# A change to a kernel

A Trainium2 kernel in Tile. Each change is traced through the code before it is run; then its result is given, and at the end why.

## The inputs

From the reference program:

~~~python
D_MODEL = 1024
BATCH = 1
SEQ = 256
DEPTH = 2
DEC_BATCH = 8
DEC_SEQ = 16
PAST_LEN = 512
CHUNK = 64
Q_BLOCK = 128
N_EVEN = (DEPTH + 1) // 2
N_ODD = DEPTH // 2
EPS = 1e-6
SB_HEADS = 8
SB_HEAD_DIM = 64
SB_WIDTH = SB_HEADS * SB_HEAD_DIM
SB_SCALE = 1.0 / math.sqrt(SB_HEAD_DIM)
CONV_DIM = D_MODEL // 2
CONV_W = 3
SGU_CHUNK = 128
SGU_GROUPS = 4
SGU_DIM = D_MODEL // 2
SGU_GROUP_DIM = SGU_DIM // SGU_GROUPS
MLA_HEADS = 8
Q_LORA = 384
KV_LORA = 256
NOPE_DIM = 64
ROPE_DIM = 32
V_DIM = 64
ROPE_THETA = 10000.0
MLA_SCALE = 1.0 / math.sqrt(NOPE_DIM + ROPE_DIM)
D_FF = 4 * D_MODEL
EVEN_SPLITS = (SB_WIDTH, 2 * SB_WIDTH, 3 * SB_WIDTH, 3 * SB_WIDTH + CONV_DIM, 3 * SB_WIDTH + 2 * CONV_DIM)
EVEN_IN = 3 * SB_WIDTH + 3 * CONV_DIM
EVEN_MIX = SB_WIDTH + CONV_DIM
ODD_SPLITS = (SGU_DIM, 2 * SGU_DIM, 2 * SGU_DIM + Q_LORA, 2 * SGU_DIM + Q_LORA + KV_LORA)
ODD_IN = 2 * SGU_DIM + Q_LORA + KV_LORA + ROPE_DIM
ODD_MIX = SGU_DIM + MLA_HEADS * V_DIM
~~~

The reference program's inputs, by name, type and shape:

~~~text
x_prompt: float32 [1, 256, 1024]
x_sample: float32 [8, 16, 1024]
cache_sb_k: float32 [1, 8, 512, 8, 64]
cache_sb_v: float32 [1, 8, 512, 8, 64]
state_conv: float32 [1, 8, 2, 512]
cache_mla_ckv: float32 [1, 8, 512, 256]
cache_mla_kpe: float32 [1, 8, 512, 32]
mix_pre_g: float32 [2, 1024]
mix_post_g: float32 [2, 1024]
ffn_pre_g: float32 [2, 1024]
ffn_post_g: float32 [2, 1024]
even_w_in: float32 [1, 1024, 3072]
even_w_conv: float32 [1, 3, 512]
even_w_out: float32 [1, 1024, 1024]
odd_w_in: float32 [1, 1024, 1696]
sgu_ln_g: float32 [1, 512]
sgu_ln_b: float32 [1, 512]
sgu_w_s: float32 [1, 4, 128, 128]
sgu_b_s: float32 [1, 4, 128]
mla_q_norm_g: float32 [1, 384]
mla_kv_norm_g: float32 [1, 256]
mla_w_uq: float32 [1, 384, 768]
mla_w_uk: float32 [1, 8, 64, 256]
mla_w_uv: float32 [1, 8, 256, 64]
odd_w_out: float32 [1, 1024, 1024]
ffn_w_up: float32 [2, 1024, 4096]
ffn_w_down: float32 [2, 4096, 1024]
~~~

## The kernel

This version passes the check below. Parts that the changes do not touch are left out, as marked.

~~~python
from contextlib import ExitStack
import numpy as np
import concourse.bass as bass
import concourse.tile as tile
from concourse import mybir
from concourse._compat import with_exitstack
F32 = mybir.dt.float32
F32R = mybir.dt.float32r
AF = mybir.ActivationFunctionType
ALU = mybir.AluOpType
AX = mybir.AxisListType
P = 128
D = 1024
KT = D // P
TP, NB, TS = 256, 8, 16
TOK = TP + NB * TS
NT = TOK // P
PAST = 512
EPS = 1e-6
H = 8
NPAIR = H // 2
MLA_SCALE = 1.0 / float(np.sqrt(96.0))
FF_HALF = 16
BIG = -float(2.0 ** 100)
G_MIX_PRE, G_MIX_POST, G_FFN_PRE, G_FFN_POST = 0, 2, 4, 6
SM_CONV, SM_QG, SM_KVG, SM_N = 64, 76, 79, 81
@with_exitstack
def encoder_step_kernel(ctx: ExitStack, tc: tile.TileContext, a):
    nc = tc.nc
    mm, act, vec, pool = nc.tensor.matmul, nc.scalar.activation, nc.vector, nc.gpsimd
    tt, stt = nc.vector.tensor_tensor, nc.vector.scalar_tensor_tensor
    const = ctx.enter_context(tc.tile_pool(name="const", bufs=1))
    res = ctx.enter_context(tc.tile_pool(name="res", bufs=1))
    ring = ctx.enter_context(tc.tile_pool(name="ring", bufs=4))
    wk = ctx.enter_context(tc.tile_pool(name="wk", bufs=1))
    ps = ctx.enter_context(tc.tile_pool(name="ps", bufs=1, space=bass.MemoryType.PSUM))
    nc.scalar.preload_act_table_set("natural_log_exp_and_others")
    def psum(tag):
        return ps.tile([P, 512], F32, name="ps_" + tag, tag=tag, bufs={"mm": 4, "at": 2, "aux": 2}[tag])
    wide = {"on": False, "n": 0}
    def psum_dense():
        tag = "mm"
        if wide["on"]:
            tag = "mm" if wide["n"] % 6 < 4 else "at"
            wide["n"] += 1
        return psum(tag)
    def load(name, dst):
        nc.sync.dma_start(out=dst, in_=a[name])
        return dst
    x = [res.tile([P, TOK], F32, name=f"x{k}") for k in range(KT)]
    XS = {}
    def new_xs():
        XS["h"] = [res.tile([P, TOK], F32R, name=f"xh{k}") for k in range(KT)]
        XS["l"] = [res.tile([P, TOK], F32R, name=f"xl{k}") for k in range(KT)]
    def xs(k):
        return XS["h"][k], XS["l"][k]
    small = load("small", const.tile([P, SM_N], F32, name="small"))
    for k in range(KT):
        nc.sync.dma_start(out=x[k], in_=a["x"][:, k, :])
    ident = load("ident", const.tile([P, P], F32, name="ident"))
    trin = load("trin", const.tile([P, P], F32, name="trin"))
    sel = load("sel", const.tile([P, 64], F32, name="sel"))
    parm = load("parm", const.tile([P, P], F32, name="parm"))
    ones = const.tile([P, 512], F32, name="ones")
    vec.memset(ones, 1.0)
    nones = const.tile([P, P], F32, name="nones")
    vec.memset(nones, -1.0)
    pones = ones[:, :P]
    epst = const.tile([P, 1], F32, name="epst")
    vec.memset(epst, EPS)
    identr = const.tile([P, P], F32R, name="identr")
    vec.tensor_copy(identr, ident)
    def gain(i, k):
        return small[:, i * KT + k:i * KT + k + 1]
    def split_into(hi, lo, src):
        nc.scalar.copy(hi, src)
        tt(out=lo, in0=src, in1=hi.bitcast(F32), op=ALU.subtract)
    def chunk(src):
        n = src.shape[-1]
        raw = ring.tile([P, 1024], F32, name="raw")
        nc.sync.dma_start(out=raw[:, :n], in_=src)
        hi = ring.tile([P, 1024], F32R, name="whi")
        lo = ring.tile([P, 1024], F32R, name="wlo")
        split_into(hi[:, :n], lo[:, :n], raw[:, :n])
        return hi, lo
    def mm3(out, w, x_, start, stop):
        mm(out, w[0], x_[0], start=start, stop=False)
        mm(out, w[0], x_[1], start=False, stop=False)
        mm(out, w[1], x_[0], start=False, stop=stop)
    def cut(pair, sl):
        return pair[0][:, sl], pair[1][:, sl]
    def rsqrt(out, src, n):
        act(out=out, in_=src, func=AF.Ln, scale=1.0 / n, bias=epst)
        act(out=out, in_=out, func=AF.Exp, scale=-0.5)
    def rstd_tokens(t, n):
        pt = psum("aux")
        for c in range(NT):
            mm(pt[:, c:c + 1], t[:, c * P:(c + 1) * P], ones[:, 0:1], start=True, stop=True)
        r = wk.tile([P, NT], F32, name="r_tok")
        rsqrt(r, pt[:, :NT], n)
        return r
    def rstd_bcast(tiles, n, name):
        pt = psum("aux")
        for j, t in enumerate(tiles):
            mm(pt[:, :TOK], pones, t, start=(j == 0), stop=(j == len(tiles) - 1))
        r = wk.tile([P, TOK], F32, name=name, tag="rpost" if name == "rkb" else name)
        rsqrt(r, pt[:, :TOK], n)
        return r
    def square_acc(acc, src, first):
        if first:
            act(out=acc, in_=src, func=AF.Square)
            return
        sq = wk.tile([P, TOK], F32, name="sq", tag="t15", bufs=3)
        act(out=sq, in_=src, func=AF.Square)
        pool.tensor_tensor(out=acc, in0=acc, in1=sq, op=ALU.add)
    class OutNorm:
        def __init__(self):
            self.acc = wk.tile([P, TOK], F32, name="acc")
            self.last = None
        def put(self, m, src):
            if m < KT - 1:
                square_acc(self.acc, src, m == 0)
            else:
                self.last = wk.tile([P, TOK], F32, name="sql", tag="t15", bufs=3)
                act(out=self.last, in_=src, func=AF.Square)
        def rstd(self):
            return rstd_bcast([self.acc, self.last], D, "rpost")
    def norms(nrm, o, g_post, g_pre):
        r = nrm.rstd() if nrm else None
        if g_pre is not None:
            new_xs()
            acc = wk.tile([P, TOK], F32, name="acc")
        for k in range(KT):
            if nrm:
                t = wk.tile([P, TOK], F32, name="pn_t", tag="t15", bufs=3)
                stt(out=t, in0=o[k], scalar=gain(g_post, k), in1=r, op0=ALU.mult, op1=ALU.mult)
                eng = pool if k % 2 and k > 1 else vec
                eng.tensor_tensor(out=x[k], in0=x[k], in1=t, op=ALU.add)
            if g_pre is None:
                nc.sync.dma_start(out=a["o_y"][:, k, :], in_=x[k])
                continue
            h, l = xs(k)
            act(out=h, in_=x[k], func=AF.Copy, scale=gain(g_pre, k))
            stt(out=l, in0=x[k], scalar=gain(g_pre, k), in1=h.bitcast(F32), op0=ALU.mult, op1=ALU.subtract)
            square_acc(acc, x[k], k == 0)
        return acc if g_pre is not None else None
    def pre_rstd(acc):
        return rstd_bcast([acc], D, "rb")
    def group(src, order, evac, ms=range(4)):
        pss = [psum_dense() for _ in ms]
        for i, c in enumerate(order):
            w = chunk(src[c])
            for kk in range(2):
                k = 2 * c + kk
                h, l = xs(k)
                first, last = i == 0 and kk == 0, i == KT // 2 - 1 and kk == 1
                ws = [cut(w, slice(kk * 512 + m * P, kk * 512 + (m + 1) * P)) for m in range(4)]
                for w_, p_ in zip(ws, pss):
                    mm(p_[:, :TOK], w_[0], h, start=first, stop=False)
                    mm(p_[:, :TOK], w_[1], h, start=False, stop=False)
                for w_, p_ in zip(ws, pss):
                    mm(p_[:, :TOK], w_[0], l, start=False, stop=last)
        for m, p_ in zip(ms, pss):
            evac(m, p_[:, :TOK])
    def dense(src, mts, rhs, nk, evac):
        for i, m in enumerate(mts):
            p_ = psum_dense()
            for c in range(0, nk, KT):
                w = chunk(src[i] if nk <= KT else src[i, c // KT])
                for kk in range(min(KT, nk)):
                    k = c + kk
                    mm3(p_[:, :TOK], cut(w, slice(kk * P, (kk + 1) * P)), rhs(k), k == 0, k == nk - 1)
            evac(m, p_[:, :TOK])
    def token_major(src, evac):
        pss = [psum("mm") for _ in range(NT)]
# ... lines 176 to 188 left out
    def out_proj(src, o, order):
        nrm = OutNorm()
        def evac(m, p_):
            nrm.put(m, p_)
            vec.tensor_copy(o[m], p_)
        for g in range(2):
            group(src[g], order, evac, range(4 * g, 4 * g + 4))
        return nrm
    NF = 4 * KT
    def mlp(layer, acc):
        wide["on"] = True
        rbs = []
        hh, hl = [None] * NF, [None] * NF
        with tc.tile_pool(name=f"mlp{layer}", bufs=1) as hp:
            def up(m, p_):
                if not rbs:
                    rbs.append(pre_rstd(acc))
                h_r = hp.tile([P, TOK], F32, name="h_r", bufs=2)
                stt(out=h_r, in0=p_, scalar=0.0, in1=rbs[0], op0=ALU.max, op1=ALU.mult)
                hh[m] = hp.tile([P, TOK], F32R, name=f"hh{m}")
                hl[m] = hp.tile([P, TOK], F32R, name=f"hl{m}")
                act(out=hh[m], in_=h_r, func=AF.Square)
                h2 = hp.tile([P, TOK], F32, name="h_2", bufs=2)
                pool.tensor_tensor(out=h2, in0=h_r, in1=h_r, op=ALU.mult)
                tt(out=hl[m], in0=h2, in1=hh[m].bitcast(F32), op=ALU.subtract)
            group(a["w_up_r"][layer], range(4), up)
            dense(a["w_up"][layer], range(4, NF), xs, KT, up)
            nrm = OutNorm()
            o = [res.tile([P, TOK], F32, name=f"o{k}", tag=f"xl{k}") for k in range(KT)]
            def down(m, p_):
                nrm.put(m, p_)
                vec.tensor_copy(o[m], p_)
            dense(a["w_down"][layer], range(KT), lambda k: (hh[k], hl[k]), NF, down)
            acc = norms(nrm, o, G_FFN_POST + layer, G_MIX_PRE + 1 if layer == 0 else None)
        wide["on"] = False
        return acc
    def split_mix(k, src):
        split_into(XS["h"][k], XS["l"][k], src)
    def softplus(hp, z, n, out):
        e = hp.tile([P, 512], F32, name="sp_e", bufs=2)
        vec.tensor_scalar(out=e[:, :n], in0=z, scalar1=40.0, scalar2=None, op0=ALU.min)
        act(out=e[:, :n], in_=e[:, :n], func=AF.Exp)
        act(out=e[:, :n], in_=e[:, :n], func=AF.Ln, bias=ones[:, 0:1])
        for sl, dst in out:
            z_, e_ = z[:, sl], e[:, sl]
            if len(dst.shape) == 3:
                z_, e_ = (t.rearrange("p (b i) -> p b i", b=NB) for t in (z_, e_))
            tt(out=dst, in0=z_, in1=e_, op=ALU.max)
    def even_layer(acc):
        rbs = []
        with tc.tile_pool(name="even", bufs=1) as hp:
            cpool = hp
            o = [hp.tile([P, TOK], F32, name=f"o{k}") for k in range(KT)]
            maskr = hp.tile([P, 512], F32R, name="maskr")
            mask = hp.tile([P, 512], F32, name="sp_e", bufs=2)
            nc.sync.dma_start(out=mask, in_=a["sb_mask"])
            vec.tensor_copy(maskr, mask)
            q, k_ = o[:NPAIR], o[NPAIR:]
            v = [hp.tile([P, 512], F32, name=f"v{t}") for t in range(NT)]
            def qk(m, p_):
                if not rbs:
                    rbs.extend((pre_rstd(acc), rstd_tokens(acc, D)))
                rb = rbs[0]
                if m < NPAIR:
                    stt(out=q[m], in0=p_, scalar=0.125, in1=rb, op0=ALU.mult, op1=ALU.mult)
                else:
                    tt(out=k_[m - NPAIR], in0=p_, in1=rb, op=ALU.mult)
                    pool.dma_start(out=a["o_sbk"][:, m - NPAIR, :], in_=k_[m - NPAIR])
            group(a["w_q"], range(4), qk)
            rb, r = rbs
            dense(a["w_k"], range(4, 8), xs, KT, qk)
            def vev(t, p_):
                act(out=v[t], in_=p_, func=AF.Copy, scale=r[:, t:t + 1])
                pool.dma_start(out=a["o_sbv"][:, t, :], in_=v[t])
            token_major(a["w_v"], vev)
            spn = hp.tile([P, NB, H, TS], F32, name="spn")
            att = hp.tile([P, NPAIR, TOK], F32, name="att")
            cmix = hp.tile([P, 4, TOK], F32, name="cmix")
            qbd = hp.tile([P, NPAIR, NB, 32], F32, name="qbd")
# ... lines 268 to 273 left out
            for p in range(NPAIR):
                po = psum("aux")
                for e in range(2):
                    h = 2 * p + e
                    rows = slice(e * 64, e * 64 + 64)
                    z = psum("at")
                    mm(z, identr, maskr, start=True, stop=False)
                    mm(z[:, 0:256], k_[p][rows, 0:128], q[p][rows, 0:256], start=False, stop=False)
                    mm(z[:, 256:384], k_[p][rows, 128:256], q[p][rows, 128:256], start=False, stop=False)
                    mm(z[:, 384:512], k_[p][rows, 256:384], q[p][rows, 256:384], start=False, stop=True)
                    sp = hp.tile([P, 512], F32, name="sp", bufs=2)[:, :384]
                    softplus(hp, z, 512, [(slice(0, 384), sp), (slice(384, 512), spn[:, :, h, :])])
                    mm(z[:, 0:384], trin, sp, start=False, stop=False, skip_group_check=True)
                    mm(z[:, 384:512], trin, spn[:, :, h, :], start=False, stop=False, skip_group_check=True)
                    mm(z[:, 128:256], nones, sp[:, 256:384], start=False, stop=True, skip_group_check=True)
                    w = hp.tile([P, 512], F32, name="w", bufs=2)
                    act(out=w, in_=z, func=AF.Exp)
                    hs = slice(h * 64, h * 64 + 64)
                    tp = (0, e * 64)
                    mm(po[rows, 0:256], v[0][:, hs], w[:, 0:256], start=True, stop=False, tile_position=tp)
                    mm(po[rows, 128:256], v[1][:, hs], w[:, 256:384], start=False, stop=True, tile_position=tp)
                    mm(po[rows, 256:384], v[2][:, hs], w[:, 384:512], start=True, stop=True, tile_position=tp)
                nc.scalar.copy(att[:, p, :], po[:, :TOK])
            pi = psum("aux")
            for b in range(NB):
                mm(pi[:, b:b + 1], spn[:, b, :, :].rearrange("p h i -> p (h i)"), nones[:, 0:1], start=True, stop=True)
            init = hp.tile([P, NB], F32, name="init")
            vec.tensor_copy(init, pi[:, :NB])
            for b in range(NB):
                kc, vc = [], []
                for c in range(2):
                    kc.append(cpool.tile([P, 2, PAST], F32, name="kc", tag="c", bufs=6))
                    nc.sync.dma_start(out=kc[c], in_=a["sb_kT"][b, :, 2 * c:2 * c + 2, :])
                for c in range(2):
                    vc.append(cpool.tile([P, 2, 512], F32, name="vc", tag="c", bufs=6))
# ... lines 309 to 313 left out
                sp = hp.tile([P, 512], F32, name="sp", bufs=2)
                softplus(hp, z, 512, [(slice(0, 512), sp)])
                cum = hp.tile([P, 512], F32, name="cum", bufs=2)
                vec.tensor_tensor_scan(out=cum, data0=ones, data1=sp, initial=0.0, op0=ALU.mult, op1=ALU.add)
                w = cum
                tt(out=w, in0=z, in1=cum, op=ALU.subtract)
# ... lines 320 to 323 left out
                wT = hp.tile([P, 512], F32, name="wT", bufs=2)
# ... lines 325 to 330 left out
                pm = hp.tile([P, P], F32, name="pm", bufs=2)
# ... lines 332 to 336 left out
            NE = TP + 2 + NB * (TS + 2)
            cst = hp.tile([P, 4, NB + 1, 2], F32, name="cst")
            nc.sync.dma_start(out=cst, in_=a["conv_state"])
            csto = hp.tile([P, 4, NB + 1, 2], F32, name="csto")
            def views(t):
                return t[:, 0:TP + 2], t[:, TP + 2:NE].rearrange("p (b i) -> p b i", b=NB)
            ring_c = {}
            def conv(m, p_):
                j, part = m // 3, m % 3
                if part == 0:
                    g = hp.tile([P, TOK], F32, name="cv_g", tag="cv", bufs=5)
                    tt(out=g, in0=p_, in1=rb, op=ALU.mult)
                    ring_c["g"] = g
                elif part == 1:
                    u = hp.tile([P, TOK], F32, name="cv_u", tag="cv", bufs=5)
                    tt(out=u, in0=p_, in1=rb, op=ALU.mult)
                    ext = hp.tile([P, NE], F32, name="cv_e", tag="cv", bufs=5)
# ... lines 354 to 362 left out
                    y = hp.tile([P, NE], F32, name="cv_y", tag="cv", bufs=5)
                    n = NE - 2
                    def wc(i):
                        return small[:, SM_CONV + 3 * j + i:SM_CONV + 3 * j + i + 1]
# ... lines 367 to 384 left out
            nrm = out_proj(a["w_out_e"], o, [2, 3, 0, 1])
            return norms(nrm, o, G_MIX_POST, G_FFN_PRE)
    def rope(hp, src, dst, rows):
        sw = hp.tile([P, TOK], F32, name="rp_s", tag="t", bufs=4)
        vec.stream_shuffle(sw[:rows], src, list(range(16, 32)) + list(range(16)))
        tt(out=sw[:rows], in0=sw[:rows], in1=ring_t["sin"][:rows], op=ALU.mult)
        tt(out=dst, in0=src, in1=ring_t["cos"][:rows], op=ALU.mult)
        tt(out=dst, in0=dst, in1=sw[:rows], op=ALU.add)
    ring_t = {}
    def odd_layer(acc):
        rbs = []
        with tc.tile_pool(name="odd", bufs=1) as hp:
            cpool = hp
            o = [hp.tile([P, TOK], F32, name=f"o{k}") for k in range(KT)]
            for n in ("cos", "sin"):
                ring_t[n] = load(n, hp.tile([P, TOK], F32, name=n))
            maskr = hp.tile([P, TOK], F32R, name="maskr")
            mask = hp.tile([P, TOK], F32, name="rp_m", tag="t", bufs=4)
            nc.sync.dma_start(out=mask, in_=a["mla_mask"])
            vec.tensor_copy(maskr, mask)
            qc = [hp.tile([P, TOK], F32, name=f"sg{i}") for i in range(3)]
            kv = [hp.tile([P, TOK], F32, name=f"kv{i}") for i in range(2)]
            qn, qo, kpe, kz = o[:4], o[4:6], o[6], o[7]
            accq = wk.tile([P, TOK], F32, name="acc")
            acck = hp.tile([P, TOK], F32, name="acck", tag="t", bufs=4)
# ... lines 410 to 427 left out
            kvh_ = hp.tile([P, 512], F32R, name="kvh", tag="vn0")
            kvl_ = hp.tile([P, 512], F32R, name="kvl", tag="vn1")
# ... lines 430 to 438 left out
            for c in range(3):
                g = small[:, SM_QG + c:SM_QG + c + 1]
                qch.append(hp.tile([P, TOK], F32R, name=f"qch{c}", tag=f"att{c}"))
                qcl.append(hp.tile([P, TOK], F32R, name=f"qcl{c}", tag=("att3", "sg3", "qx")[c]))
                act(out=qch[c], in_=qc[c], func=AF.Copy, scale=g)
                stt(out=qcl[c], in0=qc[c], scalar=g, in1=qch[c].bitcast(F32), op0=ALU.mult, op1=ALU.subtract)
            qps = hp.tile([32, NB, H, TS], F32, name="qps")
            def qev(m, p_):
                if m < NPAIR:
                    stt(out=qn[m], in0=p_, scalar=MLA_SCALE, in1=rqb, op0=ALU.mult, op1=ALU.mult)
                else:
                    qr = hp.tile([P, TOK], F32, name="qr", tag="t", bufs=4)
                    stt(out=qr, in0=p_, scalar=MLA_SCALE, in1=rqb, op0=ALU.mult, op1=ALU.mult)
                    qp = qo[m - NPAIR]
                    rope(hp, qr, qp, P)
                    for j in range(4):
                        nc.scalar.copy(qps[:, :, (m - NPAIR) * 4 + j, :],
                                       qp[32 * j:32 * j + 32, TP:].rearrange("p (b i) -> p b i", b=NB))
            dense(a["w_uq"], range(6), lambda k: (qch[k], qcl[k]), 3, qev)
            kn = [hp.tile([P, TP], F32, name=f"kn{p}") for p in range(NPAIR)]
# ... lines 459 to 465 left out
            vt = [hp.tile([P, 512], F32, name=f"vt{t}") for t in range(2)]
# ... lines 467 to 475 left out
            ql = hp.tile([P, 2, NB, H, TS], F32, name="ql")
            w_uk = load("w_ukn", ring.tile([P, 1024], F32, name="raw"))
# ... lines 478 to 490 left out
            kvn = hp.tile([P, 256], F32, name="kvn")
            nc.scalar.copy(kvn, p_[:, :256])
            att = [hp.tile([P, TOK], F32, name=f"att{p}") for p in range(NPAIR)]
            for p in range(NPAIR):
                po = psum("aux")
                for e in range(2):
                    h = 2 * p + e
                    rows = slice(e * 64, e * 64 + 64)
                    hr = slice(32 * (h % 4), 32 * (h % 4) + 32)
                    s = psum("at")
                    mm(s[:, :TOK], identr, maskr, start=True, stop=False)
                    mm(s[:, 0:128], qn[p][rows, 0:128], kn[p][rows, 0:128], start=False, stop=False)
                    mm(s[:, 0:128], qo[h // 4][hr, 0:128], kpe[hr, 0:128], start=False, stop=False)
                    mm(s[:, 128:384], qn[p][rows, 128:256], kn[p][rows, 0:256], start=False, stop=False)
                    mm(s[:, 128:384], qo[h // 4][hr, 128:256], kpe[hr, 0:256], start=False, stop=True)
                    nm = hp.tile([P, 2], F32, name="nm", bufs=2)
                    sm = hp.tile([P, 2], F32, name="sm", bufs=2)
                    pr = hp.tile([P, PAST], F32, name="pr", bufs=2)[:, :TOK]
                    qs = (slice(0, 128), slice(128, 384))
                    for i in range(2):
                        vec.reduce_max(nm[:, i:i + 1], s[:, qs[i]], axis=AX.X, negate=True)
                        act(out=pr[:, qs[i]], in_=s[:, qs[i]], func=AF.Exp, bias=nm[:, i:i + 1], accum_out=sm[:, i:i + 1])
                    vec.reciprocal(sm, sm)
                    for i in range(2):
                        vec.tensor_scalar(out=pr[:, qs[i]], in0=pr[:, qs[i]], scalar1=sm[:, i:i + 1], scalar2=None,
                                          op0=ALU.mult)
                    pt = psum("at")
                    for i in range(3):
                        nc.tensor.transpose(out=pt[:, i * P:(i + 1) * P], in_=pr[:, i * P:(i + 1) * P], identity=ident)
                    pT = hp.tile([P, 640], F32, name="pT", bufs=2)[:, :TOK]
                    nc.scalar.copy(pT, pt[:, :TOK])
                    hs = slice(h * 64, h * 64 + 64)
                    tp = (0, e * 64)
                    mm(po[rows, 0:256], vt[0][:, hs], pT[:, 0:256], start=True, stop=False, tile_position=tp)
                    mm(po[rows, 128:256], vt[1][:, hs], pT[:, 256:384], start=False, stop=True, tile_position=tp)
                nc.scalar.copy(att[p][:, :TP], po[:, :TP])
            KL = PAST + TS
            HK = KL // 2
            for b in range(NB):
                pn = hp.tile([P, P], F32, name="pn", bufs=2)
                pool.memset(pn, 0.0)
                cT = cpool.tile([P, 2, KL], F32, name="cT", tag="c", bufs=4)
                nc.sync.dma_start(out=cT[:, :, :PAST], in_=a["ckvT"][b])
                ck = cpool.tile([P, 4, 256], F32, name="ck", tag="c", bufs=4)
                nc.sync.dma_start(out=ck, in_=a["ckv"][b])
                kp = cpool.tile([32, KL], F32, name="kp", bufs=2)
# ... lines 537 to 542 left out
                mx = hp.tile([P, 2], F32, name="mx", bufs=2)
# ... lines 544 to 549 left out
                nm = hp.tile([P, 1], F32, name="nms", bufs=2)
                vec.reduce_max(nm, mx, axis=AX.X, negate=True)
                sm = hp.tile([P, 3], F32, name="sms", bufs=2)
                pr = hp.tile([P, PAST], F32, name="pr", bufs=2)
# ... lines 554 to 556 left out
                rs = hp.tile([P, 1], F32, name="rss", bufs=2)
# ... lines 558 to 562 left out
                pT = hp.tile([P, 640], F32, name="pT", bufs=2).rearrange("p (k j) -> p k j", k=5)
                nc.scalar.copy(pT[:, :4, :], pt.rearrange("p (k j) -> p k j", k=4))
                pt = psum("at")
# ... lines 566 to 570 left out
                ol = hp.tile([P, 256], F32, name="ol", tag=f"kn{b % 4}")
# ... lines 572 to 576 left out
            w_uv = load("w_uv", ring.tile([P, 1024], F32, name="raw"))
# ... lines 578 to 586 left out
            lng = load("ln_g", hp.tile([P, 512], F32, name="ln_g"))
            lnb = load("ln_b", hp.tile([P, 512], F32, name="ln_b"))
            bs = load("b_s", hp.tile([P, 4, P], F32, name="b_s"))
            ws = load("w_s", hp.tile([P, 2, 4, P], F32, name="w_s"))
# ... lines 591 to 599 left out
            vn = [hp.tile([P, 512], F32, name=f"vn{t}") for t in range(NT)]
            def vev(t, p_):
                act(out=vn[t], in_=p_, func=AF.Copy, scale=r[:, t:t + 1])
                st = hp.tile([P, 6], F32, name="bst", bufs=2)
                vec.bn_stats(st, vn[t])
                mv = hp.tile([P, 2], F32, name="bag", bufs=2)
                vec.bn_aggr(mv, st)
                rv = hp.tile([P, 1], F32, name="brv", bufs=2)
                rsqrt(rv, mv[:, 1:2], 1)
                vec.tensor_scalar(out=vn[t], in0=vn[t], scalar1=mv[:, 0:1], scalar2=rv, op0=ALU.subtract, op1=ALU.mult)
                pool.tensor_tensor(out=vn[t], in0=vn[t], in1=lng, op=ALU.mult)
                pool.tensor_tensor(out=vn[t], in0=vn[t], in1=lnb, op=ALU.add)
                if t == NT - 1:
                    pool.dma_start(out=a["o_sgu"], in_=vn[t])
            token_major(a["w_sv"], vev)
            sgs = []
            def uev(g, p_):
                u = hp.tile([P, TOK], F32, name="sg_u", tag="t", bufs=4)
# ... lines 618 to 621 left out
                sg = hp.tile([P, TOK], F32, name=f"sg{g}")
# ... lines 623 to 633 left out
            nrm = out_proj(a["w_out_o"], o, range(4))
            return norms(nrm, o, G_MIX_POST + 1, G_FFN_PRE + 1)
    acc = norms(None, None, None, G_MIX_PRE)
    acc = even_layer(acc)
    acc = mlp(0, acc)
    acc = odd_layer(acc)
    mlp(1, acc)
def _lay(w):
    kt, mt = w.shape[0] // P, w.shape[1] // P
    return w.reshape(kt, P, mt, P).transpose(2, 1, 0, 3).reshape(mt, P, kt * P)
def _rows(w, n):
    kt = w.shape[0] // P
    return w.reshape(kt // n, n, P, w.shape[1]).transpose(0, 2, 1, 3).reshape(kt // n, P, n * w.shape[1])
def _arrays(i):
# ... lines 648 to 663 left out
    c["w_out_e"] = np.stack([_rows(i["even_w_out"][0][:, g:g + 512], 2) for g in (0, 512)])
# ... lines 665 to 674 left out
    kpe = w[:, 1664:1696]
# ... lines 676 to 685 left out
    c["w_out_o"] = np.stack([_rows(i["odd_w_out"][0][:, g:g + 512], 2) for g in (0, 512)])
# ... lines 687 to 695 left out
    c["w_s"] = np.stack([wsT, np.tile(wsT[:TS, :, :TS], (NB, 1, NB))], 1)
# ... lines 697 to 699 left out
    hi, pi = r // TS, r % TS
# ... lines 701 to 703 left out
    causal = r[:, None] < r[None, :]
    block = causal & (r[:, None] // TS == r[None] // TS)
    full = np.ones((P, P), bool)
    c["sb_mask"] = np.where(np.concatenate([causal, full, causal, block], 1), 0.0, BIG).astype(f)
# ... lines 708 to 711 left out
    pos = np.concatenate([np.arange(TP), np.tile(PAST + np.arange(TS), NB)]).astype(f)
# ... lines 713 to 715 left out
    c["cos"] = np.tile(cos, (8, 1))
    c["sin"] = np.tile(np.concatenate([-sin, sin], 0), (4, 1))
    return {n: np.ascontiguousarray(v) for n, v in c.items()}
_OUTS = {"o_y": (P, KT, TOK), "o_sbk": (P, NPAIR, TOK), "o_sbv": (P, NT, 512), "o_conv": (P, 4, NB + 1, 2),
         "o_ckv": (P, 2, TOK), "o_kpe": (32, TOK), "o_sgu": (P, 512)}
def kernel(**inputs):
# ... lines 722 to 726 left out
    for n, v in arrays.items():
        aps[n] = nc.dram_tensor("in_" + n, v.shape, mybir.dt.from_np(v.dtype), kind="ExternalInput").ap()
    for n, s in _OUTS.items():
        aps[n] = nc.dram_tensor("out_" + n, s, F32, kind="ExternalOutput").ap()
# ... lines 731 to 739 left out
    kpe = got["o_kpe"].T
# ... lines 741 to 745 left out
    return tuple(np.ascontiguousarray(t) for t in out)
~~~

## The check

Each version is built for the chip and then run in the instruction-level simulator with its race detector on. The run must end, and the outputs must be finite and agree with the reference within bounds. A version can fail by a data race, a semaphore race, a deadlock, NaN or inf, wrong values, a read of memory that it has not written, or a refusal by the build. The simulator fills memory that was never written with NaN and refuses most reads of bytes that still belong to an earlier tile. Tile gives a tile its slot at its first write; tiles of one tag take their slots in the order in which the code first writes them, while other ready work may be reordered; a deadlock over slots is found when the kernel is built.

## Change 1, to the kernel above

~~~diff
--- before.py
+++ after.py
@@ -36,18 +36,19 @@
     ps = ctx.enter_context(tc.tile_pool(name="ps", bufs=1, space=bass.MemoryType.PSUM))
     nc.scalar.preload_act_table_set("natural_log_exp_and_others")
     def psum(tag):
-        return ps.tile([P, 512], F32, name="ps_" + tag, tag=tag, bufs={"mm": 4, "at": 2, "aux": 2}[tag])
+        return ps.tile([P, 512], F32, name="ps_" + tag, tag=tag, bufs={"mm": 3, "at": 3, "aux": 2}[tag])
     wide = {"on": False, "n": 0}
     def psum_dense():
         tag = "mm"
         if wide["on"]:
-            tag = "mm" if wide["n"] % 6 < 4 else "at"
+            tag = "mm" if wide["n"] % 6 < 3 else "at"
             wide["n"] += 1
         return psum(tag)
     def load(name, dst):
         nc.sync.dma_start(out=dst, in_=a[name])
         return dst
-    x = [res.tile([P, TOK], F32, name=f"x{k}") for k in range(KT)]
+    xall = res.tile([P, KT, TOK], F32, name="x")
+    x = [xall[:, k, :] for k in range(KT)]
     XS = {}
     def new_xs():
         XS["h"] = [res.tile([P, TOK], F32R, name=f"xh{k}") for k in range(KT)]
@@ -55,21 +56,17 @@
     def xs(k):
         return XS["h"][k], XS["l"][k]
     small = load("small", const.tile([P, SM_N], F32, name="small"))
-    for k in range(KT):
-        nc.sync.dma_start(out=x[k], in_=a["x"][:, k, :])
-    ident = load("ident", const.tile([P, P], F32, name="ident"))
-    trin = load("trin", const.tile([P, P], F32, name="trin"))
-    sel = load("sel", const.tile([P, 64], F32, name="sel"))
-    parm = load("parm", const.tile([P, P], F32, name="parm"))
+    for k in range(0, KT, 2):
+        nc.scalar.dma_start(out=xall[:, k:k + 2, :], in_=a["x"][:, k:k + 2, :])
     ones = const.tile([P, 512], F32, name="ones")
     vec.memset(ones, 1.0)
-    nones = const.tile([P, P], F32, name="nones")
+    nones = const.tile([P, 1], F32, name="nones")
     vec.memset(nones, -1.0)
     pones = ones[:, :P]
     epst = const.tile([P, 1], F32, name="epst")
     vec.memset(epst, EPS)
+    ident = const.tile([P, P], F32, name="ident")
     identr = const.tile([P, P], F32R, name="identr")
-    vec.tensor_copy(identr, ident)
     def gain(i, k):
         return small[:, i * KT + k:i * KT + k + 1]
     def split_into(hi, lo, src):
@@ -125,7 +122,7 @@
                 act(out=self.last, in_=src, func=AF.Square)
         def rstd(self):
             return rstd_bcast([self.acc, self.last], D, "rpost")
-    def norms(nrm, o, g_post, g_pre):
+    def norms(nrm, o, g_pre):
         r = nrm.rstd() if nrm else None
         if g_pre is not None:
             new_xs()
@@ -133,21 +130,28 @@
         for k in range(KT):
             if nrm:
                 t = wk.tile([P, TOK], F32, name="pn_t", tag="t15", bufs=3)
-                stt(out=t, in0=o[k], scalar=gain(g_post, k), in1=r, op0=ALU.mult, op1=ALU.mult)
-                eng = pool if k % 2 and k > 1 else vec
-                eng.tensor_tensor(out=x[k], in0=x[k], in1=t, op=ALU.add)
+                e1 = e2 = vec
+                if g_pre is None:
+                    e1 = e2 = pool if k in (1, 4) else vec
+                elif k % 2 and k > 1:
+                    e2 = pool
+                e1.tensor_tensor(out=t, in0=o[k], in1=r, op=ALU.mult)
+                e2.tensor_tensor(out=x[k], in0=x[k], in1=t, op=ALU.add)
             if g_pre is None:
-                nc.sync.dma_start(out=a["o_y"][:, k, :], in_=x[k])
+                (nc.sync if k % 2 else nc.scalar).dma_start(out=a["o_y"][:, k, :], in_=x[k])
                 continue
             h, l = xs(k)
-            act(out=h, in_=x[k], func=AF.Copy, scale=gain(g_pre, k))
+            if k < 2:
+                vec.tensor_scalar(out=h, in0=x[k], scalar1=gain(g_pre, k), scalar2=None, op0=ALU.mult)
+            else:
+                act(out=h, in_=x[k], func=AF.Copy, scale=gain(g_pre, k))
             stt(out=l, in0=x[k], scalar=gain(g_pre, k), in1=h.bitcast(F32), op0=ALU.mult, op1=ALU.subtract)
             square_acc(acc, x[k], k == 0)
         return acc if g_pre is not None else None
     def pre_rstd(acc):
         return rstd_bcast([acc], D, "rb")
     def group(src, order, evac, ms=range(4)):
-        pss = [psum_dense() for _ in ms]
+        pss = [psum(t) for t in ("mm", "mm", "mm", "at")]
         for i, c in enumerate(order):
             w = chunk(src[c])
             for kk in range(2):
@@ -186,13 +190,13 @@
                     mm(pss[t], l[:, sl], w_[0], start=False, stop=(k == KT - 1))
         for t in range(NT):
             evac(t, pss[t])
-    def out_proj(src, o, order):
+    def out_proj(src, o, order, g_post):
         nrm = OutNorm()
         def evac(m, p_):
             nrm.put(m, p_)
-            vec.tensor_copy(o[m], p_)
-        for g in range(2):
-            group(src[g], order, evac, range(4 * g, 4 * g + 4))
+            vec.tensor_scalar(out=o[m], in0=p_, scalar1=gain(g_post, m), scalar2=None, op0=ALU.mult)
+        group(src[0], order, evac)
+        dense(src[1], range(4, 8), xs, KT, evac)
         return nrm
     NF = 4 * KT
     def mlp(layer, acc):
@@ -217,32 +221,31 @@
             o = [res.tile([P, TOK], F32, name=f"o{k}", tag=f"xl{k}") for k in range(KT)]
             def down(m, p_):
                 nrm.put(m, p_)
-                vec.tensor_copy(o[m], p_)
+                vec.tensor_scalar(out=o[m], in0=p_, scalar1=gain(G_FFN_POST + layer, m), scalar2=None, op0=ALU.mult)
             dense(a["w_down"][layer], range(KT), lambda k: (hh[k], hl[k]), NF, down)
-            acc = norms(nrm, o, G_FFN_POST + layer, G_MIX_PRE + 1 if layer == 0 else None)
+            acc = norms(nrm, o, G_MIX_PRE + 1 if layer == 0 else None)
         wide["on"] = False
         return acc
     def split_mix(k, src):
         split_into(XS["h"][k], XS["l"][k], src)
-    def softplus(hp, z, n, out):
-        e = hp.tile([P, 512], F32, name="sp_e", bufs=2)
-        vec.tensor_scalar(out=e[:, :n], in0=z, scalar1=40.0, scalar2=None, op0=ALU.min)
-        act(out=e[:, :n], in_=e[:, :n], func=AF.Exp)
-        act(out=e[:, :n], in_=e[:, :n], func=AF.Ln, bias=ones[:, 0:1])
-        for sl, dst in out:
-            z_, e_ = z[:, sl], e[:, sl]
-            if len(dst.shape) == 3:
-                z_, e_ = (t.rearrange("p (b i) -> p b i", b=NB) for t in (z_, e_))
-            tt(out=dst, in0=z_, in1=e_, op=ALU.max)
+    def softplus(hp, z, n, out, order=None, **dims):
+        e = hp.tile([P, 512], F32, name="sp_e", bufs=3)[:, :n]
+        vec.tensor_scalar(out=e, in0=z, scalar1=40.0, scalar2=None, op0=ALU.min)
+        act(out=e, in_=e, func=AF.Exp)
+        act(out=e, in_=e, func=AF.Ln, bias=ones[:, 0:1])
+        if order:
+            z, e = z.rearrange(order, **dims), e.rearrange(order, **dims)
+        tt(out=out, in0=z, in1=e, op=ALU.max)
     def even_layer(acc):
         rbs = []
         with tc.tile_pool(name="even", bufs=1) as hp:
             cpool = hp
             o = [hp.tile([P, TOK], F32, name=f"o{k}") for k in range(KT)]
-            maskr = hp.tile([P, 512], F32R, name="maskr")
-            mask = hp.tile([P, 512], F32, name="sp_e", bufs=2)
-            nc.sync.dma_start(out=mask, in_=a["sb_mask"])
-            vec.tensor_copy(maskr, mask)
+            masks = []
+            for n in ("sb_mask_new", "sb_mask"):
+                m_ = load(n, hp.tile([P, 512], F32, name="sp_e", bufs=3))
+                masks.append(hp.tile([P, 512], F32R, name=n))
+                vec.tensor_copy(masks[-1], m_)
             q, k_ = o[:NPAIR], o[NPAIR:]
             v = [hp.tile([P, 512], F32, name=f"v{t}") for t in range(NT)]
             def qk(m, p_):
@@ -255,6 +258,11 @@
                     tt(out=k_[m - NPAIR], in0=p_, in1=rb, op=ALU.mult)
                     pool.dma_start(out=a["o_sbk"][:, m - NPAIR, :], in_=k_[m - NPAIR])
             group(a["w_q"], range(4), qk)
+            load("ident", ident)
+            vec.tensor_copy(identr, ident)
+            trin = load("trin", hp.tile([P, P], F32, name="trin"))
+            sel = load("sel", hp.tile([P, 64], F32, name="sel"))
+            parm = load("parm", hp.tile([P, P], F32, name="parm"))
             rb, r = rbs
             dense(a["w_k"], range(4, 8), xs, KT, qk)
             def vev(t, p_):
@@ -271,35 +279,29 @@
                 rows = slice(e * 64, e * 64 + 64)
                 pool.tensor_copy(out=qbd[rows, p, :, e * 16:e * 16 + 16],
                                  in_=q[p][rows, TP:].rearrange("p (b i) -> p b i", b=NB))
-            for p in range(NPAIR):
-                po = psum("aux")
-                for e in range(2):
+            po = psum("aux")
+            for e in range(2):
+                rows = slice(e * 64, e * 64 + 64)
+                z = psum("at")
+                mm(z, identr, masks[0], start=True, stop=False)
+                for p in range(NPAIR):
+                    mm(z[:, p * P:(p + 1) * P], k_[p][rows, TP:], q[p][rows, TP:], start=False, stop=(p == NPAIR - 1))
+                sp = spn[:, :, e::2, :]
+                softplus(hp, z, 512, sp, "p (g b i) -> p b g i", g=NPAIR, b=NB)
+                mm(z, trin, sp.rearrange("p b g i -> p g b i"), start=False, stop=True, skip_group_check=True)
+                w = hp.tile([P, 512], F32, name="w", bufs=2)
+                act(out=w, in_=z, func=AF.Exp)
+                for p in range(NPAIR):
                     h = 2 * p + e
-                    rows = slice(e * 64, e * 64 + 64)
-                    z = psum("at")
-                    mm(z, identr, maskr, start=True, stop=False)
-                    mm(z[:, 0:256], k_[p][rows, 0:128], q[p][rows, 0:256], start=False, stop=False)
-                    mm(z[:, 256:384], k_[p][rows, 128:256], q[p][rows, 128:256], start=False, stop=False)
-                    mm(z[:, 384:512], k_[p][rows, 256:384], q[p][rows, 256:384], start=False, stop=True)
-                    sp = hp.tile([P, 512], F32, name="sp", bufs=2)[:, :384]
-                    softplus(hp, z, 512, [(slice(0, 384), sp), (slice(384, 512), spn[:, :, h, :])])
-                    mm(z[:, 0:384], trin, sp, start=False, stop=False, skip_group_check=True)
-                    mm(z[:, 384:512], trin, spn[:, :, h, :], start=False, stop=False, skip_group_check=True)
-                    mm(z[:, 128:256], nones, sp[:, 256:384], start=False, stop=True, skip_group_check=True)
-                    w = hp.tile([P, 512], F32, name="w", bufs=2)
-                    act(out=w, in_=z, func=AF.Exp)
-                    hs = slice(h * 64, h * 64 + 64)
-                    tp = (0, e * 64)
-                    mm(po[rows, 0:256], v[0][:, hs], w[:, 0:256], start=True, stop=False, tile_position=tp)
-                    mm(po[rows, 128:256], v[1][:, hs], w[:, 256:384], start=False, stop=True, tile_position=tp)
-                    mm(po[rows, 256:384], v[2][:, hs], w[:, 384:512], start=True, stop=True, tile_position=tp)
-                nc.scalar.copy(att[:, p, :], po[:, :TOK])
+                    mm(po[rows, p * P:(p + 1) * P], v[2][:, h * 64:h * 64 + 64], w[:, p * P:(p + 1) * P], start=True,
+                       stop=True, tile_position=(0, e * 64))
+            nc.scalar.copy(att[:, :, TP:], po.rearrange("p (g t) -> p g t", g=NPAIR))
             pi = psum("aux")
             for b in range(NB):
-                mm(pi[:, b:b + 1], spn[:, b, :, :].rearrange("p h i -> p (h i)"), nones[:, 0:1], start=True, stop=True)
+                mm(pi[:, b:b + 1], spn[:, b, :, :].rearrange("p h i -> p (h i)"), nones, start=True, stop=True)
             init = hp.tile([P, NB], F32, name="init")
             vec.tensor_copy(init, pi[:, :NB])
-            for b in range(NB):
+            def past(b):
                 kc, vc = [], []
                 for c in range(2):
                     kc.append(cpool.tile([P, 2, PAST], F32, name="kc", tag="c", bufs=6))
@@ -312,11 +314,10 @@
                     mm(z[32 * p:32 * p + 32, :], qbd[:, p, b, :], kc[p // 2][:, p % 2, :], start=True, stop=True,
                        tile_position=(0, 32 * p))
                 sp = hp.tile([P, 512], F32, name="sp", bufs=2)
-                softplus(hp, z, 512, [(slice(0, 512), sp)])
-                cum = hp.tile([P, 512], F32, name="cum", bufs=2)
-                vec.tensor_tensor_scan(out=cum, data0=ones, data1=sp, initial=0.0, op0=ALU.mult, op1=ALU.add)
-                w = cum
-                tt(out=w, in0=z, in1=cum, op=ALU.subtract)
+                softplus(hp, z, 512, sp)
+                w = hp.tile([P, 512], F32, name="cum", bufs=2)
+                vec.tensor_tensor_scan(out=w, data0=ones, data1=sp, initial=0.0, op0=ALU.mult, op1=ALU.add)
+                tt(out=w, in0=z, in1=w, op=ALU.subtract)
                 act(out=w, in_=w, func=AF.Exp, bias=init[:, b:b + 1])
                 pt = psum("at")
                 for k in range(4):
@@ -334,6 +335,29 @@
                 mm(pa[:, :64], pm, sel, start=True, stop=True)
                 dst = att[:, :, TP + b * 16:TP + (b + 1) * 16]
                 tt(out=dst, in0=pa[:, :64].rearrange("p (g i) -> p g i", g=NPAIR), in1=dst, op=ALU.add)
+            def prompt(h):
+                p, e = h // 2, h % 2
+                rows = slice(e * 64, e * 64 + 64)
+                z = psum("at")
+                mm(z[:, :TOK], identr, masks[1][:, :TOK], start=True, stop=False)
+                mm(z[:, 0:256], k_[p][rows, 0:128], q[p][rows, 0:256], start=False, stop=False)
+                mm(z[:, 256:384], k_[p][rows, 128:256], q[p][rows, 128:256], start=False, stop=True)
+                sp = hp.tile([P, 512], F32, name="sp", bufs=2)[:, :TOK]
+                softplus(hp, z[:, :TOK], TOK, sp)
+                mm(z[:, :TOK], trin, sp, start=False, stop=False, skip_group_check=True)
+                mm(z[:, 128:256], nones128, sp[:, 256:384], start=False, stop=True, skip_group_check=True)
+                w = hp.tile([P, 512], F32, name="w", bufs=2)
+                act(out=w[:, :TOK], in_=z[:, :TOK], func=AF.Exp)
+                po = psum("aux")
+                hs = slice(h * 64, h * 64 + 64)
+                tp = (0, e * 64)
+                mm(po[rows, 0:256], v[0][:, hs], w[:, 0:256], start=True, stop=False, tile_position=tp)
+                mm(po[rows, 128:256], v[1][:, hs], w[:, 256:384], start=False, stop=True, tile_position=tp)
+                nc.scalar.copy(att[rows, p, :TP], po[rows, :TP])
+            nones128 = nones.broadcast_to([P, P])
+            for i in range(NB):
+                past(i)
+                prompt(i)
             NE = TP + 2 + NB * (TS + 2)
             cst = hp.tile([P, 4, NB + 1, 2], F32, name="cst")
             nc.sync.dma_start(out=cst, in_=a["conv_state"])
@@ -382,8 +406,8 @@
                 split_mix(4 + j, cmix[:, j, :])
             for p in range(NPAIR):
                 split_mix(p, att[:, p, :])
-            nrm = out_proj(a["w_out_e"], o, [2, 3, 0, 1])
-            return norms(nrm, o, G_MIX_POST, G_FFN_PRE)
+            nrm = out_proj((a["w_out_e_r"], a["w_out_e"]), o, [2, 3, 0, 1], G_MIX_POST)
+            return norms(nrm, o, G_FFN_PRE)
     def rope(hp, src, dst, rows):
         sw = hp.tile([P, TOK], F32, name="rp_s", tag="t", bufs=4)
         vec.stream_shuffle(sw[:rows], src, list(range(16, 32)) + list(range(16)))
@@ -491,42 +515,41 @@
             kvn = hp.tile([P, 256], F32, name="kvn")
             nc.scalar.copy(kvn, p_[:, :256])
             att = [hp.tile([P, TOK], F32, name=f"att{p}") for p in range(NPAIR)]
-            for p in range(NPAIR):
+            def prompt(h):
+                p, e = h // 2, h % 2
+                rows = slice(e * 64, e * 64 + 64)
+                hr = slice(32 * (h % 4), 32 * (h % 4) + 32)
+                s = psum("at")
+                mm(s[:, :TOK], identr, maskr, start=True, stop=False)
+                mm(s[:, 0:128], qn[p][rows, 0:128], kn[p][rows, 0:128], start=False, stop=False)
+                mm(s[:, 0:128], qo[h // 4][hr, 0:128], kpe[hr, 0:128], start=False, stop=False)
+                mm(s[:, 128:384], qn[p][rows, 128:256], kn[p][rows, 0:256], start=False, stop=False)
+                mm(s[:, 128:384], qo[h // 4][hr, 128:256], kpe[hr, 0:256], start=False, stop=True)
+                nm = hp.tile([P, 2], F32, name="nm", bufs=2)
+                sm = hp.tile([P, 2], F32, name="sm", bufs=2)
+                pr = hp.tile([P, PAST], F32, name="pr", bufs=2)[:, :TOK]
+                qs = (slice(0, 128), slice(128, 384))
+                for i in range(2):
+                    vec.reduce_max(nm[:, i:i + 1], s[:, qs[i]], axis=AX.X, negate=True)
+                    act(out=pr[:, qs[i]], in_=s[:, qs[i]], func=AF.Exp, bias=nm[:, i:i + 1], accum_out=sm[:, i:i + 1])
+                vec.reciprocal(sm, sm)
+                for i in range(2):
+                    vec.tensor_scalar(out=pr[:, qs[i]], in0=pr[:, qs[i]], scalar1=sm[:, i:i + 1], scalar2=None,
+                                      op0=ALU.mult)
+                pt = psum("at")
+                for i in range(3):
+                    nc.tensor.transpose(out=pt[:, i * P:(i + 1) * P], in_=pr[:, i * P:(i + 1) * P], identity=ident)
+                pT = hp.tile([P, 640], F32, name="pT", bufs=2)[:, :TOK]
+                nc.scalar.copy(pT, pt[:, :TOK])
                 po = psum("aux")
-                for e in range(2):
-                    h = 2 * p + e
-                    rows = slice(e * 64, e * 64 + 64)
-                    hr = slice(32 * (h % 4), 32 * (h % 4) + 32)
-                    s = psum("at")
-                    mm(s[:, :TOK], identr, maskr, start=True, stop=False)
-                    mm(s[:, 0:128], qn[p][rows, 0:128], kn[p][rows, 0:128], start=False, stop=False)
-                    mm(s[:, 0:128], qo[h // 4][hr, 0:128], kpe[hr, 0:128], start=False, stop=False)
-                    mm(s[:, 128:384], qn[p][rows, 128:256], kn[p][rows, 0:256], start=False, stop=False)
-                    mm(s[:, 128:384], qo[h // 4][hr, 128:256], kpe[hr, 0:256], start=False, stop=True)
-                    nm = hp.tile([P, 2], F32, name="nm", bufs=2)
-                    sm = hp.tile([P, 2], F32, name="sm", bufs=2)
-                    pr = hp.tile([P, PAST], F32, name="pr", bufs=2)[:, :TOK]
-                    qs = (slice(0, 128), slice(128, 384))
-                    for i in range(2):
-                        vec.reduce_max(nm[:, i:i + 1], s[:, qs[i]], axis=AX.X, negate=True)
-                        act(out=pr[:, qs[i]], in_=s[:, qs[i]], func=AF.Exp, bias=nm[:, i:i + 1], accum_out=sm[:, i:i + 1])
-                    vec.reciprocal(sm, sm)
-                    for i in range(2):
-                        vec.tensor_scalar(out=pr[:, qs[i]], in0=pr[:, qs[i]], scalar1=sm[:, i:i + 1], scalar2=None,
-                                          op0=ALU.mult)
-                    pt = psum("at")
-                    for i in range(3):
-                        nc.tensor.transpose(out=pt[:, i * P:(i + 1) * P], in_=pr[:, i * P:(i + 1) * P], identity=ident)
-                    pT = hp.tile([P, 640], F32, name="pT", bufs=2)[:, :TOK]
-                    nc.scalar.copy(pT, pt[:, :TOK])
-                    hs = slice(h * 64, h * 64 + 64)
-                    tp = (0, e * 64)
-                    mm(po[rows, 0:256], vt[0][:, hs], pT[:, 0:256], start=True, stop=False, tile_position=tp)
-                    mm(po[rows, 128:256], vt[1][:, hs], pT[:, 256:384], start=False, stop=True, tile_position=tp)
-                nc.scalar.copy(att[p][:, :TP], po[:, :TP])
+                hs = slice(h * 64, h * 64 + 64)
+                tp = (0, e * 64)
+                mm(po[rows, 0:256], vt[0][:, hs], pT[:, 0:256], start=True, stop=False, tile_position=tp)
+                mm(po[rows, 128:256], vt[1][:, hs], pT[:, 256:384], start=False, stop=True, tile_position=tp)
+                nc.scalar.copy(att[p][rows, :TP], po[rows, :TP])
             KL = PAST + TS
             HK = KL // 2
-            for b in range(NB):
+            def past(b):
                 pn = hp.tile([P, P], F32, name="pn", bufs=2)
                 pool.memset(pn, 0.0)
                 cT = cpool.tile([P, 2, KL], F32, name="cT", tag="c", bufs=4)
@@ -562,18 +585,21 @@
                     nc.tensor.transpose(out=pt[:, k * P:(k + 1) * P], in_=pr[:, k * P:(k + 1) * P], identity=ident)
                 pT = hp.tile([P, 640], F32, name="pT", bufs=2).rearrange("p (k j) -> p k j", k=5)
                 nc.scalar.copy(pT[:, :4, :], pt.rearrange("p (k j) -> p k j", k=4))
-                pt = psum("at")
+                pt = psum("aux")
                 nc.tensor.transpose(out=pt[:, :P], in_=pn, identity=ident)
                 vec.tensor_copy(pT[:, 4, :], pt[:, :P])
                 po = psum("aux")
                 for k in range(5):
                     mm(po[:, :256], pT[:, k, :], ck[:, k, :] if k < 4 else kvn, start=(k == 0), stop=(k == 4))
-                ol = hp.tile([P, 256], F32, name="ol", tag=f"kn{b % 4}")
+                ol = hp.tile([P, 256], F32, name="ol", tag="t", bufs=4)
                 act(out=ol, in_=po[:, :256], func=AF.Copy, scale=rs)
                 pt = psum("aux")
                 for c in range(2):
                     nc.tensor.transpose(out=pt[:, c * P:(c + 1) * P], in_=ol[:, c * P:(c + 1) * P], identity=ident)
                 vec.tensor_copy(ql[:, :, b, :, :], pt[:, :256].rearrange("p (c h i) -> p c h i", c=2, h=H))
+            for i in range(NB):
+                past(i)
+                prompt(i)
             w_uv = load("w_uv", ring.tile([P, 1024], F32, name="raw"))
             for p in range(NPAIR):
                 po = psum("aux")
@@ -631,9 +657,9 @@
             new_xs()
             for k in range(KT):
                 split_mix(k, sgs[k] if k < 4 else att[k - 4])
-            nrm = out_proj(a["w_out_o"], o, range(4))
-            return norms(nrm, o, G_MIX_POST + 1, G_FFN_PRE + 1)
-    acc = norms(None, None, None, G_MIX_PRE)
+            nrm = out_proj((a["w_out_o_r"], a["w_out_o"]), o, range(4), G_MIX_POST + 1)
+            return norms(nrm, o, G_FFN_PRE + 1)
+    acc = norms(None, None, G_MIX_PRE)
     acc = even_layer(acc)
     acc = mlp(0, acc)
     acc = odd_layer(acc)
@@ -661,7 +687,8 @@
     c["w_v"] = _rows(w[:, 1024:1536], 2)
     post, pre, u = _lay(w[:, 1536:2048]), _lay(w[:, 2048:2560]), _lay(w[:, 2560:])
     c["w_conv_in"] = np.stack([pre, u, post], 1).reshape(12, P, D)
-    c["w_out_e"] = np.stack([_rows(i["even_w_out"][0][:, g:g + 512], 2) for g in (0, 512)])
+    c["w_out_e_r"] = _rows(i["even_w_out"][0][:, :512], 2)
+    c["w_out_e"] = _lay(i["even_w_out"][0][:, 512:])
     c["w_up_r"] = np.stack([_rows(i["ffn_w_up"][l][:, :512], 2) for l in range(2)])
     c["w_up"] = np.stack([_lay(i["ffn_w_up"][l][:, 512:]) for l in range(2)])
     c["w_down"] = np.stack([_lay(i["ffn_w_down"][l]).reshape(KT, P, 4, D).transpose(0, 2, 1, 3) for l in range(2)])
@@ -683,7 +710,8 @@
     c["w_ukn"] = uk.reshape(NPAIR, P, 256).transpose(1, 0, 2).reshape(P, 1024)
     c["w_ukc"] = uk.reshape(512, 256).T.reshape(2, P, 512).transpose(1, 0, 2).reshape(P, 1024)
     c["w_uv"] = i["mla_w_uv"][0].transpose(1, 0, 2).reshape(2, P, 512).transpose(1, 0, 2).reshape(P, 1024)
-    c["w_out_o"] = np.stack([_rows(i["odd_w_out"][0][:, g:g + 512], 2) for g in (0, 512)])
+    c["w_out_o_r"] = _rows(i["odd_w_out"][0][:, :512], 2)
+    c["w_out_o"] = _lay(i["odd_w_out"][0][:, 512:])
     ckv = i["cache_mla_ckv"][0]
     c["ckvT"] = ckv.reshape(NB, PAST, 2, P).transpose(0, 3, 2, 1)
     c["ckv"] = ckv.reshape(NB, 4, P, 256).transpose(0, 2, 1, 3)
@@ -704,7 +732,8 @@
     causal = r[:, None] < r[None, :]
     block = causal & (r[:, None] // TS == r[None] // TS)
     full = np.ones((P, P), bool)
-    c["sb_mask"] = np.where(np.concatenate([causal, full, causal, block], 1), 0.0, BIG).astype(f)
+    c["sb_mask"] = np.where(np.concatenate([causal, full, causal, full], 1), 0.0, BIG).astype(f)
+    c["sb_mask_new"] = np.where(np.tile(block, (1, 4)), 0.0, BIG).astype(f)
     m = np.zeros((P, TOK), f)
     m[:64, 64:128] = BIG
     m[:64, 320:384] = BIG
~~~

### Trace

1. Hunks in order.
- `psum`: bufs mm 4→3, at 2→3, aux 2. `psum_dense` splits 3/3.
- `x`: one tile `xall`, with `x[k]` as slices, loaded in four DMAs on the scalar queue.
- `trin`, `sel`, `parm` move to the even pool. `ident` is declared early and loaded later. `nones` shrinks to [P,1].
- `norms`: loses `g_post`; engine choice changes; `h` comes from vector for k<2.
- `group`: fixed tags mm, mm, mm, at.
- `out_proj`: one `group` plus one `dense`; the gain is applied on evacuation. `down` does the same.
- `softplus`: single output with an optional rearrange; `sp_e` bufs 3.
- `even_layer`: two masks, a batched new-token block, then `past(i)` and `prompt(i)` interleaved.
- `odd_layer`: the same interleaving, one `pt` moved to aux, `ol` moved to tag `t`.
- Host: `w_out_*_r`, `w_out_*`, `sb_mask`, `sb_mask_new`.

2. PSUM. 3+3+2 = 8 banks of 2 KiB, all of PSUM. `group` holds 3 mm and 1 at. `token_major` holds NT = 3 mm, exactly the new count. `dense` holds one at a time. Widened, n%6 = 0,1,2 take mm and 3,4,5 take at. The first evac of `group(a["w_q"], ...)` calls `pre_rstd` and `rstd_tokens`, each on aux, each read at once by `rsqrt`. No cycle. `lat` is left out, so its use of mm is unseen.

3. `x`. DMAs k = 0,2,4,6 fill `xall[:, k:k+2, :]`, all eight slices. `x[7]` is covered by the last. The output DMAs alternate sync and scalar, both HWDGE queues; Tile orders each behind its add.

4. Is `ident` read before it is written? The start only allocates. `load("ident", ident)` and `vec.tensor_copy(identr, ident)` come after `group(a["w_q"], ...)`; the first printed reader is `mm(z, identr, masks[0], ...)`, later. `norms`, `group` and `rstd_*` read only `ones`, `epst` and `small`. `trin`, `sel`, `parm` are now local to `even_layer`; the printed odd code names none of them. Some odd lines are left out.

5. Arithmetic in `norms`. Before: o·gain·r. Now evac writes p·gain(g_post, m), then o·r is added. `nrm.put(m, p_)` still squares the raw p_, so the norm is unchanged. The `G_MIX_POST + 1` and `G_FFN_POST + layer` indices are kept. Through `e1` and `e2` Pool touches only SBUF tiles `o`, `r`, `t`, `x`, so the ban on GpSimd in PSUM is respected. `h` by `tensor_scalar` into F32R has the destination type that the vector copy to `identr` has; `l` subtracts the actual `h`.

6. `out_proj`. `group(src[0], ...)` uses m 0..3 with `_rows(..[:, :512], 2)`, chunks [P,1024]. `dense(src[1], range(4,8), xs, KT, evac)` takes `src[i]`, i 0..3, from `_lay` with shape (4,P,1024); slice kk·128 matches `xs(kk)`. m = 7 triggers `self.last`. The tiles `o` alias q and k_, whose readers are earlier; Tile orders the overwrites.

7. New-token block. `z`: the identity matmul with start covers all 512 columns, so every bit is set. Four matmuls then add keys×queries at column p·128. p=0: columns 0:128; p=3: 384:512 with stop. K rows are e·64 throughout one bank. Softplus reads z after the stop at p=3, then `trin` accumulates on set bits. `sp = spn[:, :, e::2, :]` is [128,8,4,16], heads 2g+e. z viewed "p (g b i) -> p b g i" is also [128,8,4,16]. Is that legal? Three free dims fit the 3-D patterns of tensor_tensor; one source is PSUM, the other SBUF. The matmul reads `sp` permuted back to g,b,i order, 512 elements, matching z. Both e values together fill all of `spn` before `pi`.

8. Output of that block: `po[rows, p*P:(p+1)*P]`, start=True each time. The Trainium skill's PSUM page says first_mm clears bits over the bank and quadrants, not data, and nothing accumulates afterwards, so earlier columns survive. e=0 fills partitions 0–63, e=1 fills 64–127, each 512 columns; the full copy to `att[:, :, TP:]` reads only written words. The mask is `block` four times: right for each pair.

9. `prompt(h)` in even. Mask columns 0:384 are causal, full, causal, as before. Scores: 0:256 key block 0, 256:384 key block 1. `sp[:, 256:384]` summed negatively into 128:256 matches the old term. `sp` and `w` are written over 384 columns and read over 384. `po` rows 0:256 start, then 128:256 accumulates on set bits; both halves end up in att[rows, p, :TP] over h = 0..7. `nones128` is a step-0 view of a written tile, used as stationary: value −1 everywhere. SBUF rules want the partition dim to step one row, as it does here. Whether the builder takes such a view is not stated; a zero column step is an ordinary element step. `nones128` is bound before the first call.

10. `att` new-token columns: `past(b)` adds to columns TP+16b, written first by the copy of step 8. `prompt` writes columns below TP. Disjoint.

11. Slots in the even loop. Each of `sp`, `w`, `cum`, `sp_e` is released within its body. kc/vc take 4 of 6 `c` slots per trip, as before. at has 3; z lives until the subtraction or exponential, then `pt`. No trip needs its own later release.

12. Odd loop. Does interleaving clobber kn? `ol` used `kn{b % 4}`; now tag "t", while `prompt` still reads kn up to h=7. `ol` is 1024 bytes in a 1536-byte slot. Printed `t` users (`mask`, `acck`, `qr`, `rp_s`) finish earlier. aux sequence in `past`: pt, po, pt, with 2 slots; the third waits for the first pt's `vec.tensor_copy`, which depends on nothing later. Closed. `att[p][rows, :TP]` by halves covers all 128 rows. `pr` and `pT` are shared, 2 slots each, and a body uses one of each.

13. Space, even phase: res 36,864; ring 49,152; wk about 10.8 KB; const about 3.5 KB; even pool about 101 KB with the extra mask, `sp_e` slot and three constants. About 200,000 bytes against about 212,992. More than 5 KiB remains. The mlp and odd phases lose const bytes.

14. Softplus values: z = −2^100 gives exp 0, ln 1 = 0, max 0. The scan output `w` is then `z − w` in place elementwise, as `cum` was. No NaN source.

15. Weighing. No printed line shows a fault. The riskiest new accesses are the step-0 stationary `nones128`, whose bytes `vec.memset(nones, -1.0)` writes, and the permuted `spn` views, closed by matching g,b,i order. Residual doubt lies in `lat` with three mm banks, in hidden uses of the moved constants, and in builder acceptance of the views. The forecast is a pass.

Verdict before the run: it passes the check (chance of passing: 85 in 100).

### Result

The version passed the check.

## Why change 1 passed

A near version was refused by the build:

~~~text
ValueError: I-8537: Engine Pool is invalid for TensorScalarPtr instruction. Must be DVE. A scalar_tensor_tensor runs only on the Vector engine (DVE), and the compiler refuses the program. Use nc.vector.scalar_tensor_tensor
  line 761, in kernel: encoder_step_kernel(tc, aps)
  line 666, in encoder_step_kernel: mlp(1, acc)
  line 226, in mlp: acc = norms(nrm, o, G_FFN_POST + layer, G_MIX_PRE + 1 if layer == 0 else None)
  line 138, in norms: e1.scalar_tensor_tensor(out=t, in0=o[k], scalar=gain(g_post, k), in1=r, op0=ALU.mult, op1=ALU.mult)
~~~

From that version to this one (the hunks that bear on the fault; 3 others are left out):

~~~diff
--- before.py
+++ after.py
@@ -133,8 +133,8 @@
                 e1 = e2 = vec
                 if g_pre is None:
-                    e1 = e2 = pool if k in (1, 4, 6) else vec
+                    e1 = e2 = pool if k in (1, 4) else vec
                 elif k % 2 and k > 1:
                     e2 = pool
-                e1.scalar_tensor_tensor(out=t, in0=o[k], scalar=gain(g_post, k), in1=r, op0=ALU.mult, op1=ALU.mult)
+                e1.tensor_tensor(out=t, in0=o[k], in1=r, op=ALU.mult)
                 e2.tensor_tensor(out=x[k], in0=x[k], in1=t, op=ALU.add)
             if g_pre is None:
@@ -191,9 +191,9 @@
         for t in range(NT):
             evac(t, pss[t])
-    def out_proj(src, o, order):
+    def out_proj(src, o, order, g_post):
         nrm = OutNorm()
         def evac(m, p_):
             nrm.put(m, p_)
-            vec.tensor_copy(o[m], p_)
+            vec.tensor_scalar(out=o[m], in0=p_, scalar1=gain(g_post, m), scalar2=None, op0=ALU.mult)
         group(src[0], order, evac)
         dense(src[1], range(4, 8), xs, KT, evac)
@@ -222,7 +222,7 @@
             def down(m, p_):
                 nrm.put(m, p_)
-                vec.tensor_copy(o[m], p_)
+                vec.tensor_scalar(out=o[m], in0=p_, scalar1=gain(G_FFN_POST + layer, m), scalar2=None, op0=ALU.mult)
             dense(a["w_down"][layer], range(KT), lambda k: (hh[k], hl[k]), NF, down)
-            acc = norms(nrm, o, G_FFN_POST + layer, G_MIX_PRE + 1 if layer == 0 else None)
+            acc = norms(nrm, o, G_MIX_PRE + 1 if layer == 0 else None)
         wide["on"] = False
         return acc
@@ -592,5 +592,5 @@
                 for k in range(5):
                     mm(po[:, :256], pT[:, k, :], ck[:, k, :] if k < 4 else kvn, start=(k == 0), stop=(k == 4))
-                ol = hp.tile([P, 256], F32, name="ol", tag=f"kn{b % 4}")
+                ol = hp.tile([P, 256], F32, name="ol", tag="t", bufs=4)
                 act(out=ol, in_=po[:, :256], func=AF.Copy, scale=rs)
                 pt = psum("aux")
~~~

The easiest place to break was the last `norms` call, from `mlp(1, acc)`. There `g_pre` is None, so `e1 = e2 = pool if k in (1, 4) else vec` puts both operations on Pool for two values of k. In this version the first is `e1.tensor_tensor(out=t, in0=o[k], in1=r, op=ALU.mult)`, a two-input form that the passing kernel already issued on Pool for the add.

The near version issued `e1.scalar_tensor_tensor(...)` there, with Pool chosen at k 1, 4 and 6. The build stopped: "Engine Pool is invalid for TensorScalarPtr instruction. Must be DVE." That rule comes from the message. The starting kernel used the fused form too, but bound to vector as `stt`.

The gain still has to enter once. `out_proj` and `down` now apply it with `vec.tensor_scalar(out=o[m], in0=p_, scalar1=gain(...), ...)`. This reads PSUM on vector, while `nrm.put(m, p_)` squares the ungained values, so the norm is unchanged.

The near version also gave `ol` the tag `kn{b % 4}`, though the interleaved `prompt` still reads `kn`. Its refusal came first, so whether that tag would have deadlocked is not run; tag `t` removes the question.

On a chip. No chip run of this version is shown, and a pass in the simulator leaves that open.

The trace in hindsight. The forecast was right. Step 5 decided the arithmetic: one gain, with the norm taken from raw `p_`. For Pool it tested only the PSUM ban, not which instructions Pool accepts, and that was the near version's fault. Step 12 closed the `kn` reuse soundly, though its list of `t` users omits the later `sg_u`. Step 13 recounts to 199,700 bytes over the printed tiles, agreeing with its figure. Step 15 ranked `nones128` and the `spn` views as riskiest; the pass settles that build and simulator accept both, and settles the doubt about three `mm` banks in `lat`. Steps 2 and 4 rested partly on left-out lines.

To carry over. When a change moves elementwise work to Pool through an engine variable, check each instruction form on every value the variable takes, besides operand memory: the build accepts `tensor_tensor` there and refuses `scalar_tensor_tensor`. If a gain is split out of the fused form, check that it is applied exactly once and outside the norm.
